# A change to a kernel

A Trainium2 kernel in raw Bass. Each change is traced through the code before it is run; then its result is given, and at the end why.

## The inputs

From the reference program:

~~~python
D_MODEL = 1024
BATCH = 1
SEQ = 512
DEPTH = 1
RW_HEADS = 16
RW_HEAD_DIM = 64
RW_WIDTH = RW_HEADS * RW_HEAD_DIM
LORA_DECAY = 64
LORA_AAA = 64
LORA_VRES = 32
LORA_GATE = 160
CONV_WIDTH = 1024
CONV_K = 3
MEM_LEN = 256
MEM_HEADS = 4
MEM_HEAD_DIM = D_MODEL // MEM_HEADS
N_GROUPS = 4
EXPERTS_PER_GROUP = 4
N_EXPERTS = N_GROUPS * EXPERTS_PER_GROUP
TOP_K_IN_GROUP = 2
D_EXPERT = 512
RMS_EPS = 1e-6
LNX_EPS = 64e-5
L2_EPS = 1e-12
RW_COLS = 3 * RW_WIDTH + LORA_DECAY + LORA_AAA + LORA_GATE
CONV_COLS = 3 * CONV_WIDTH
GATE_COLS = 2 * D_MODEL
IN_COLS = RW_COLS + CONV_COLS + GATE_COLS
kernel_name = "hybrid_rwkv7_shortconv_memxattn_hmoe"
~~~

The reference program's inputs, by name, type and shape:

~~~text
x: float32 [1, 512, 1024]
mem: float32 [1, 256, 1024]
norm_mix: float32 [1, 1024]
w_in: float32 [1, 1024, 8480]
mu_in: float32 [1, 3360]
w_vres_in: float32 [0, 1024, 32]
mu_vres: float32 [0, 32]
w0: float32 [1, 1024]
w_decay_up: float32 [1, 64, 1024]
a0: float32 [1, 1024]
w_aaa_up: float32 [1, 64, 1024]
w_gate_up: float32 [1, 160, 1024]
v0: float32 [0, 1024]
w_vres_up: float32 [0, 32, 1024]
k_k: float32 [1, 1024]
k_a: float32 [1, 1024]
r_k: float32 [1, 16, 64]
lnx_g: float32 [1, 1024]
lnx_b: float32 [1, 1024]
conv_w: float32 [1, 3, 1024]
gate_b: float32 [1, 2048]
w_br_a: float32 [1, 1024, 1024]
w_br_b: float32 [1, 1024, 1024]
w_mix_out: float32 [1, 1024, 1024]
norm_memq: float32 [1, 1024]
norm_memkv: float32 [1, 1024]
wq_mem: float32 [1, 1024, 1024]
wkv_mem: float32 [1, 1024, 2048]
wo_mem: float32 [1, 1024, 1024]
norm_ffn: float32 [1, 1024]
router_g: float32 [1, 1024, 4]
router_g_b: float32 [1, 4]
router_e: float32 [1, 1024, 16]
router_e_b: float32 [1, 16]
w_e_gate: float32 [1, 16, 1024, 512]
w_e_up: float32 [1, 16, 1024, 512]
w_e_down: float32 [1, 16, 512, 1024]
norm_f: float32 [1024]
~~~

## The kernel

This version passes the check below. Parts that the changes do not touch are left out, as marked.

~~~python
import concourse.bass as bass
from concourse import mybir
# ... lines 3 to 8 stand in the diff
P = 128
D = 1024
T = 512
KT = D // P
TT = T // P
HEADS, HD = 16, 64
PAIRS = HEADS // 2
C = 32
NCH = T // C
MEM = 256
MH, MHD = 4, 256
NG, EPG = 4, 4
NE = NG * EPG
DE = 512
SLOTS = P
RMS_EPS, LNX_EPS = 1e-6, 64e-5
EXP_M_HALF = 0.6065306597126334
RW_COLS = 3 * D + 64 + 64 + 160
CONV0 = RW_COLS
GATE0 = RW_COLS + 3 * D
class Steps:
    def __init__(self, eng, sem):
        self.eng, self.sem, self.n, self.i, self.per = eng, sem, 0, None, 0
    def value(self):
        return self.n if self.i is None else self.i * self.per + self.n
    def __call__(self, ins):
        ins.then_inc(self.sem, 1)
        self.n += 1
        self.eng.wait_ge(self.sem, self.value())
    def last(self, ins):
        ins.then_inc(self.sem, 1)
        self.n += 1
    def wait(self):
        self.eng.wait_ge(self.sem, self.value())
    def enter(self, i, per):
        self.i, self.per, self.base = i, per, self.n
    def leave(self, turns):
        assert self.n - self.base == self.per, (self.n - self.base, self.per)
        self.n, self.i = self.base + turns * self.per, None
def build_trunk(nc, x, mem, norm_mix, w_in, mu_in, w0, w_decay_up, a0, w_aaa_up, w_gate_up, k_k, k_a, r_k,
                lnx_g, lnx_b, conv_w, gate_b, w_br_a, w_br_b, w_mix_out, norm_memq, norm_memkv, wq_mem,
                wkv_mem, wo_mem, norm_ffn, router_g, router_g_b, router_e, router_e_b, w_e_gate, w_e_up,
                w_e_down, norm_f, out):
    whole = ExitStack()
    def dram(name, shape, dt=F32):
        return nc.dram_tensor(name, shape, dt).ap()
    x_scr = dram("x_scr", [P, KT, T])
    og_scr = dram("og_scr", [P, KT, T])
    ya_scr = dram("ya_scr", [P, KT, T])
# ... lines 58 to 63 stand in the diff
    tok_scr = dram("tok_scr", [NE * T, 1], I32)
    y_scr = dram("y_scr", [NE * T, D])
    with whole:
        class Area:
            parts = 0
            sems = []
# ... lines 70 to 78 left out
            def sb(self, name, shape, dt=F32):
                return self.stack.enter_context(nc.sbuf_tensor(f"{name}_{self.part}", shape, dt))
            def sem(self, name):
                sem = nc.alloc_semaphore(f"{name}_{self.part}")
                Area.sems.append(sem)
                return sem
        top = Area(whole)
        bank = [whole.enter_context(nc.psum_tensor(f"bank{i}", [P, 512], F32)) for i in range(8)]
        ident = top.sb("ident", [P, P])
        mean_ones = top.sb("mean_ones", [P, P])
# ... lines 89 to 91 left out
        eps_col = top.sb("eps_col", [P, 2])
# ... lines 93 to 95 left out
        def param(name, ap, n, tile):
            at = sum(r[2] for r in rows if r[3] == tile)
            rows.append((name, ap, n, tile, at))
            where[name] = tile * P + at
# ... lines 100 to 116 left out
        def col(name, j=0, n=1):
            at = where[name]
            return pcol[:, bass.ds(at + j, n)]
# ... lines 120 to 132 left out
        ring = ring_stack.enter_context(nc.sbuf_tensor("ring_rkv", [P, 2, KT, 512], F32))
        w_loaded = [w.sem("w_loaded0"), w.sem("w_loaded1")]
        def w_cols(c0, n):
            return w_in[0, :, bass.ds(c0, n)].rearrange("(k p) c -> p k c", p=P)
        with ExitStack() as s:
# ... lines 138 to 140 left out
            xT, sq, rstd = rkv[:, 8:16, :], rkv[:, 16:24, :], lq_flat[:, 0:T]
            const_step, consts, prow_clear, prow_in, x_in = map(a.sem, ("const_step", "consts", "prow_clear", "prow_in", "x_in"))
            pcol_T, x_T, x_out, sq_ok, mean_ok, dve_step, xn_ok, stored, std_ok = map(
# ... lines 144 to 146 left out
            def _(pool):
                step = Steps(pool, const_step)
                step(nc.gpsimd.memset(ident[:, :], 0.0))
                step(nc.gpsimd.affine_select(out=ident[:, :], in_=ident[:, :], compare_op=ALU.not_equal, fill=1.0,
                                             base=0, pattern=[[-1, P]], channel_multiplier=1))
                step(nc.gpsimd.memset(earlier[:, :], 0.0))
                step(nc.gpsimd.affine_select(out=earlier[:, :], in_=earlier[:, :], compare_op=ALU.is_ge, fill=1.0,
                                             base=0, pattern=[[-1, P]], channel_multiplier=1))
# ... lines 155 to 159 left out
            def _(sp):
                sp.dma_start(x_tok[:, :, :], x[0, :, :].rearrange("(i p) d -> p i d", p=P)).then_inc(x_in, 16)
                sp.wait_ge(prow_clear, 1)
                for name, ap, n, tile, at in rows:
                    sp.dma_start(prow[at:at + n, tile, :], ap).then_inc(prow_in, 16)
                sp.dma_start(prow[32:33, 1, 0:32], mu_in[0:1, 3328:3360]).then_inc(prow_in, 16)
                for u in range(2):
                    sp.dma_start(ring[:, u, :, :], w_cols(u * 512, 512)).then_inc(w_loaded[u], 16)
                sp.wait_ge(x_out, KT)
                sp.dma_start(x_scr, xT[:, :, :]).then_inc(stored, 16)
                sp.wait_ge(stored, 16)
# ... lines 171 to 190 left out
            def _(act):
                for k in range(KT):
                    act.wait_ge(x_T, k + 1)
                    nc.scalar.activation(xT[:, k, :], bank[k % 4][:, :], ACT.Copy).then_inc(x_out, 1)
                    nc.scalar.activation(sq[:, k, :], bank[k % 4][:, :], ACT.Square).then_inc(sq_ok, 1)
                act.wait_ge(dve_step, 5)
                nc.scalar.activation(rstd[:, :], rstd[:, :], ACT.Sqrt).then_inc(std_ok, 1)
# ... lines 198 to 216 left out
        with ExitStack() as s0:
            with ExitStack() as s:
# ... lines 219 to 276 left out
                def _(act):
                    with act.Fori(0, 6) as i:
                        for q in range(4):
                            act.wait_ge(mm_ok, i * 4 + q + 1)
                            nc.scalar.activation(rkv[:, bass.ds(i * 4 + q, 1), :], bank[q][:, :].rearrange("p (a t) -> p a t", a=1), ACT.Copy,
                                                 scale=one_minus_mu[:, bass.ds(i * 4 + q, 1)]).then_inc(part1, 1)
                    for q in range(3):
                        n = (P, P, 32)[q]
                        act.wait_ge(mm_ok, 24 + q + 1)
                        nc.scalar.activation(lora[0:n, q, :], bank[q][0:n, :], ACT.Copy,
                                             scale=one_minus_mu[0:n, 24 + q:25 + q]).then_inc(part1, 1)
# ... lines 288 to 318 left out
            with ExitStack() as s:
# ... lines 320 to 324 left out
                sq, kb, conv_x = ssq, w_log, conv_y
# ... lines 326 to 343 left out
                def _(sp):
                    def conv_weights(j, q):
                        src = (0, 2, 1)[q] * D + CONV0
# ... lines 347 to 379 left out
                def _(act):
                    with act.Fori(0, PAIRS) as j:
# ... lines 382 to 396 left out
                        nc.scalar.activation(ka[:, :], tile(aa, j), ACT.Identity, scale=col("k_a", j),
                                             bias=one_minus_ka[:, bass.ds(j, 1)]).then_inc(ka_ok, 1)
# ... lines 399 to 444 left out
                def _(dve):
# ... lines 446 to 451 left out
                    with dve.Fori(0, PAIRS) as j:
# ... lines 453 to 455 left out
                        nc.vector.tensor_tensor_scan(w_log[:, :], not_first[:, :], tile(decay, j), 0.0, ALU.mult, ALU.add).then_inc(wlog_ok, 1)
# ... lines 457 to 462 left out
                        nc.vector.scalar_tensor_tensor(out=rk[:, :], in0=r, scalar=col("r_k", j), in1=k, op0=ALU.mult, op1=ALU.mult).then_inc(rk_ok, 1)
                        dve.wait_ge(wcum_ok, j + 1)
                        lqj = lq[:, bass.ds(j, 1), :, :, :]
# ... lines 466 to 476 left out
                        nc.vector.tensor_copy(w_end[:, :, bass.ds(j, 1)], chunks(w_cum[:, :])[:, :, C - 1:C]).then_inc(wend_ok, 1)
# ... lines 478 to 483 left out
                        for g in range(2):
                            dve.wait_ge(sc_mm, 2 * j + g + 3)
                            nc.vector.tensor_tensor(sc[:, bass.ds(j, 1), 8 * g:8 * g + 8, :, :].rearrange("p j c a t -> p (j c) (a t)"),
# ... lines 487 to 490 left out
                        nc.vector.scalar_tensor_tensor(out=conv_y[:, :], in0=conv_u[:, 1:T + 1], scalar=col("conv_w", j + 8), in1=conv_y[:, :],
                                                       op0=ALU.mult, op1=ALU.add).then_inc(c2_ok, 1)
                        dve.wait_ge(c2_ok, j + 1)
                        nc.vector.scalar_tensor_tensor(out=conv_y[:, :], in0=conv_u[:, 0:T], scalar=col("conv_w", j), in1=conv_y[:, :],
                                                       op0=ALU.mult, op1=ALU.add).then_inc(c3_ok, 1)
                        dve.wait_ge(c3_ok, j + 1)
                        dve.wait_ge(cb_mm, j + 1)
                        nc.vector.tensor_tensor(conv_y[:, :], conv_y[:, :], bank[6][:, :], ALU.mult).then_inc(yb_ok, 1)
                        dve.wait_ge(yb_ok, j + 1)
                        dve.sem_inc(yb_free, 1)
        early.close()
        with ExitStack() as s:
# ... lines 503 to 520 stand in the diff
                dve.wait_ge(m_in, 16)
                for n in range(1, C - 1):
                    left, later = n, C - 1 - n
                    pr = prod[:, :, 0:left * later].rearrange("p h (j t) -> p h j t", j=left)
                    step(nc.vector.tensor_tensor(pr, inv[:, :, 0:n, n:n + 1].to_broadcast([P, 2, left, later]),
                                                 inv[:, :, n:n + 1, n + 1:C].to_broadcast([P, 2, left, later]), ALU.mult))
                    step(nc.vector.tensor_tensor(inv[:, :, 0:n, n + 1:C], inv[:, :, 0:n, n + 1:C], pr, ALU.add))
                flat_inv = inv[:, :, :, :].rearrange("p h s t -> p h (s t)")
                nc.vector.tensor_scalar(flat_inv[:, :, 0:C * C:C + 1], flat_inv[:, :, 0:C * C:C + 1], 1.0, None, ALU.add).then_inc(solved, 1)
        yT = rkv[:, 0:8, :]
        with ExitStack() as s:
# ... lines 532 to 541 left out
            gw_in = [a.sem(f"gw_in{n}") for n in range(4)]
            gate_out = [a.sem(f"gate_out{n}") for n in range(2)]
            g_mm, gate_ok = a.sem("g_mm"), a.sem("gate_ok")
            head_is = a.sb("head_is", [P, 2])
            (clear, spread, turned, tt_in0, tt_in1, q_mm, q_ok, u_mm, u_ok, s_mm, s_added, s_ok, y_mm, y_ok) = map(
                a.sem, ("clear", "spread", "turned", "tt_in0", "tt_in1", "q_mm", "q_ok", "u_mm", "u_ok", "s_mm", "s_added", "s_ok", "y_mm", "y_ok"))
# ... lines 548 to 575 left out
            def _(pool):
                for u in range(2):
                    nc.gpsimd.memset(ttx[u][:, :, :, :], 0.0)
                    nc.gpsimd.memset(lqx[u][:, :, :, :, :], 0.0)
                    nc.gpsimd.memset(lbx[u][:, :, :], 0.0)
                nc.gpsimd.memset(state[:, :, :], 0.0).then_inc(clear, 1)
            @block.scalar
            def _(act):
                act.wait_ge(clear, 2)
                def spread_chunk(c):
# ... lines 586 to 588 left out
                    for h in range(2):
                        hs = slice(HD * h, HD * h + HD)
                        nc.scalar.activation(lqx[x][hs, :, :, h, :], lq[hs, :, c, :, :], ACT.Copy).then_inc(spread, 1)
                        nc.scalar.activation(scx[x][:, :, :, h, :], sc[:, :, c, :, :], ACT.Copy,
                                             scale=head_is[:, h:h + 1]).then_inc(spread, 1)
# ... lines 594 to 610 left out
            def _(dve):
# ... lines 612 to 616 left out
                def turn_chunk(c):
# ... lines 618 to 620 left out
                    for h in range(2):
                        for half in range(2):
                            src = slice(HD * h + C * half, HD * h + C * half + C)
# ... lines 624 to 705 left out
        with ExitStack() as s:
# ... lines 707 to 717 left out
            def _(sp):
                sp.dma_start(og, og_scr).then_inc(og_in, 16)
                sp.dma_start(bonus, bonus_scr).then_inc(og_in, 16)
                sp.wait_ge(gated, KT)
                sp.dma_start(ya_scr, yT).then_inc(ya_out, 16)
                sp.wait_ge(ya_out, 16)
            @block.tensor
            def _(pe):
                for j in range(KT):
                    if j >= 4:
                        pe.wait_ge(centred, j - 3)
                    nc.tensor.matmul(bank[j % 4][:, :], head_ones[:, :], yT[:, j, :], start=True, stop=True).then_inc(mean_mm, 1)
                for j in range(KT):
                    pe.wait_ge(sq_ok, j + 1)
                    if j >= 4:
                        pe.wait_ge(rstd_ok, j - 3)
                    nc.tensor.matmul(bank[4 + j % 4][:, :], head_ones[:, :], y_sq[:, ts(j)], start=True, stop=True).then_inc(var_mm, 1)
            @block.vector
            def _(dve):
                for j in range(KT):
                    dve.wait_ge(mean_mm, j + 1)
                    nc.vector.scalar_tensor_tensor(out=yf[:, ts(j)], in0=bank[j % 4][:, :], scalar=-1.0 / HD, in1=yf[:, ts(j)],
                                                   op0=ALU.mult, op1=ALU.add).then_inc(centred, 1)
                dve.wait_ge(rstd_ok, KT + 1)
# ... lines 742 to 744 left out
                for j in range(KT):
                    dve.wait_ge(affine, j + 1)
                    nc.vector.tensor_tensor(yf[:, ts(j)], yf[:, ts(j)], bonus[:, ts(j)], ALU.add).then_inc(with_bonus, 1)
# ... lines 748 to 751 left out
            def _(act):
                for j in range(KT):
                    act.wait_ge(centred, j + 1)
                    nc.scalar.activation(y_sq[:, ts(j)], yf[:, ts(j)], ACT.Square).then_inc(sq_ok, 1)
                for j in range(KT):
                    act.wait_ge(var_mm, j + 1)
                    nc.scalar.activation(y_rstd[:, ts(j)], bank[4 + j % 4][:, :], ACT.Ln, scale=1.0 / HD, bias=eps_col[:, 1:2]).then_inc(rstd_ok, 1)
                act.wait_ge(rstd_ok, KT)
                nc.scalar.activation(y_rstd, y_rstd, ACT.Exp, scale=-0.5).then_inc(rstd_ok, 1)
                for j in range(KT):
                    act.wait_ge(scaled, j + 1)
                    nc.scalar.activation(yf[:, ts(j)], yf[:, ts(j)], ACT.Identity, scale=col("lnx_g", j), bias=col("lnx_b", j)).then_inc(affine, 1)
        wkv.close()
        dense = ExitStack()
        d = Area(dense)
        x2T = d.sb("x2T", [P, KT, T])
# ... lines 768 to 818 stand in the diff
                if i == 0 and h >= 1:
                    pe.wait_ge(S["pT_ok"], 2 * h)
                for m in range(2):
                    last = nc.tensor.transpose(bank[2 + m][:, i * P:(i + 1) * P], prob[:, n % 2, m * P:(m + 1) * P], ident[:, :])
                last.then_inc(S["p_T"], 1)
            def values(pe, h):
# ... lines 825 to 843 stand in the diff
                    dve.wait_ge(S["o_mm"], 2 * (h - 1))
                for m in range(2):
# ... lines 846 to 900 stand in the diff
                        if n >= 2:
                            pe.wait_ge(S["exp_ok"], n - 1)
                        for k in range(2):
                            last = nc.tensor.matmul(bank[n % 2][:, 0:MEM], qT[:, 2 * h + k, i * P:(i + 1) * P], kT[:, 2 * h + k, :],
                                                    start=(k == 0), stop=(k == 1))
                        last.then_inc(S["s_mm"], 1)
                        if n >= 1:
                            transpose_probs(pe, n - 1)
                        if i == 0 and h >= 1:
# ... lines 910 to 948 stand in the diff
                        act.wait_ge(S["nmax_ok"], n + 1)
                        if n >= 2:
                            act.wait_ge(S["p_T"], n - 1)
# ... lines 952 to 992 stand in the diff
                        dve.wait_ge(S["s_mm"], n + 1)
                        nc.vector.reduce_max(small[:, 3, n:n + 1], bank[n % 2][:, 0:MEM], AX.X).then_inc(S["max_ok"], 1)
                        dve.wait_ge(S["max_ok"], n + 1)
                        nc.vector.tensor_scalar(small[:, 0, n:n + 1], small[:, 3, n:n + 1], -(MHD ** -0.5), None, ALU.mult).then_inc(S["nmax_ok"], 1)
                        dve.wait_ge(S["exp_ok"], n + 1)
                        nc.vector.reciprocal(small[:, 2, n:n + 1], small[:, 1, n:n + 1]).then_inc(S["inv_ok"], 1)
                        dve.wait_ge(S["inv_ok"], n + 1)
# ... lines 1000 to 1009 stand in the diff
        Area.recycle()
        moe = d
        x2_tok = moe.sb("x2_tok", [P, TT, D])
        rows_i = moe.sb("rows_i", [P, TT, 2], I32)
        weight = moe.sb("weight", [P, TT, 2])
        most_i = moe.sb("most_i", [P, 1], I32)
# ... lines 1016 to 1019 left out
        wdn = [weights.sb(f"wd{u}", [P, DE // P, D]) for u in range(2)]
        gu_in = [weights.sem("gu_in0"), weights.sem("gu_in1")]
        dn_in = [weights.sem("dn_in0"), weights.sem("dn_in1")]
        def load_weights(sp, e, u):
            for dst, src in ((wg[u], w_e_gate), (wu[u], w_e_up)):
                sp.dma_start(dst[:, :, :], src[0, bass.ds(e, 1), :, :].rearrange("e (k p) f -> p (e k) f", p=P)).then_inc(gu_in[u], 16)
            sp.dma_start(wdn[u][:, :, :], w_e_down[0, bass.ds(e, 1), :, :].rearrange("e (k p) f -> p (e k) f", p=P)).then_inc(dn_in[u], 16)
        with ExitStack() as s:
            a = Area(s)
            hnT = a.sb("hnT", [P, KT, T])
            hn_tok = a.sb("hn_tok", [P, TT, D])
            sq = a.sb("sq", [P, KT, T])
            rstd = a.sb("rstd", [P, T])
# ... lines 1033 to 1036 left out
            base = a.sb("base", [P, NE])
# ... lines 1038 to 1052 left out
            names = ("router_in bias_in sq_ok mean_mm ms_ok std_ok rstd_ok hn_ok x_T hn_T x_tok_ok hn_tok_ok logit_mm small_step exp_in exp_ok chosen_ok place_mm "
                     "rows_ok hn_out zero_ok zeroed token_ok scattered consts pool_step").split()
            S = {n: a.sem(n) for n in names}
# ... lines 1056 to 1146 left out
                nc.vector.tensor_scalar(rstd[:, :], bank[4][:, :], RMS_EPS, None, ALU.add).then_inc(S["ms_ok"], 1)
# ... lines 1148 to 1240 left out
            def _(pool):
                pool.wait_ge(S["toks_in"], 16)
                for e in range(NE):
                    if e >= 2:
                        pool.wait_ge(S["xg_T"], 2 * (e - 1))
                    nc.gpsimd.indirect_dma_start(xg[e % 2][:, :], None, hn_scr, bass.IndirectOffsetOnAxis(ap=toks[:, e:e + 1], axis=0)).then_inc(xg_in[e % 2], 16)
# ... lines 1247 to 1345 left out
            def _(pool):
                with pool.If(overfull(pool)):
                    with pool.Fori(0, NE) as e:
                        for c in range(MORE):
                            pool.wait_ge(R["tok_in"], e * (16 * MORE) + 16 * (c + 1))
                            pool.sem_inc(S["toks_in"], 1)
                            nc.gpsimd.indirect_dma_start(xg[0][:, :], None, hn_scr, bass.IndirectOffsetOnAxis(ap=tok1[:, 0:1], axis=0)).then_inc(R["x_in"], 16)
# ... lines 1353 to 1377 left out
            def _(act):
                with act.If(overfull(act)):
                    with act.Fori(0, NE) as e:
                        for c in range(MORE):
                            m = e * MORE + (c + 1)
                            act.wait_ge(R["x_T"], m)
                            nc.scalar.activation(xgT[0][:, 0:4, :], bank[2][:, :].rearrange("p (k s) -> p k s", k=4), ACT.Copy)
                            nc.scalar.activation(xgT[0][:, 4:8, :], bank[3][:, :].rearrange("p (k s) -> p k s", k=4), ACT.Copy).then_inc(R["xT_ok"], 1)
                            act.wait_ge(R["gate_mm"], m)
                            nc.scalar.activation(silu[:, :], bank[0][:, :], ACT.Silu).then_inc(R["silu_ok"], 1)
# ... lines 1388 to 1413 left out
            def _(pool):
                def pick(written):
                    for i in range(TT):
                        for n in range(2):
                            nc.gpsimd.indirect_dma_start(picked[:, i, n, :], None, y_scr[0:written, :], bass.IndirectOffsetOnAxis(ap=rows_i[:, i, n:n + 1], axis=0)).then_inc(picked_in[i], 16)
                with pool.If(pool.value_load(most_i[0:1, 0:1], min_val=0, max_val=T) > SLOTS):
                    pick(NE * T)
                with pool.Else():
                    pick(NE * SLOTS)
# ... lines 1423 to 1441 left out
            def _(act):
                for i in range(TT):
                    act.wait_ge(S["added"], 2 * i + 2)
                    nc.scalar.activation(sqf[:, i, :], x2_tok[:, i, :], ACT.Square, accum_out=ssq[:, i:i + 1]).then_inc(S["ssq_ok"], 1)
                for i in range(TT):
                    act.wait_ge(S["mean_ok"], i + 1)
                    nc.scalar.activation(ssq[:, i:i + 1], ssq[:, i:i + 1], ACT.Sqrt).then_inc(S["std_ok"], 1)
            @block.sync
            def _(sp):
                sp.dma_start(gf[:, :], norm_f.unsqueeze(0).to_broadcast([P, D])).then_inc(S["gf_in"], 16)
                for i in range(TT):
                    sp.wait_ge(S["res_ok"], i + 1)
                    sp.dma_start(out[0, i * P:(i + 1) * P, :], res[:, i, :]).then_inc(S["out_ok"], 16)
                sp.wait_ge(S["out_ok"], 16 * TT)
# ... lines 1456 to 1475 left out
~~~

## The check

Each version is built for the chip and then run in the instruction-level simulator with its race detector on. The run must end, and the outputs must be finite and agree with the reference within bounds. A version can fail by a data race, a semaphore race, a deadlock, NaN or inf, wrong values, a read of memory that it has not written, or a refusal by the build. The simulator fills memory that was never written with NaN and refuses most reads of bytes that still belong to an earlier tile.

## Change 1, to the kernel above

~~~diff
--- before.py
+++ after.py
@@ -3,6 +3,7 @@
 from contextlib import ExitStack
 F32 = mybir.dt.float32
 I32 = mybir.dt.int32
+F32R = mybir.dt.float32r
 ALU = mybir.AluOpType
 ACT = mybir.ActivationFunctionType
 AX = mybir.AxisListType
@@ -58,6 +59,7 @@
     bonus_scr = dram("bonus_scr", [P, KT, T])
     yb_scr = dram("yb_scr", [P, KT, T])
     gates_scr = dram("gates_scr", [P, 2 * KT, T])
+    kv_scr = dram("kv_scr", [P, KT * MEM + 2 * D])
     m_scr = dram("m_scr", [PAIRS * NCH, 2, C, C])
     t_scr = dram("t_scr", [PAIRS * NCH, 2, C, C])
     hn_scr = dram("hn_scr", [T, D])
@@ -503,18 +505,86 @@
             a = Area(s)
             inv = a.sb("inv", [P, 2, C, C])
             prod = a.sb("prod", [P, 2, C * C // 4])
+            MG = 256
+            mem_w = a.sb("mem_w", [P, 2, KT, MG])
+            memT = a.sb("memT", [P, KT, MEM])
+            kv = a.sb("kv", [P, KT * MEM + 2 * D])
+            mem_rstd = a.sb("mem_rstd", [P, MEM])
+            mem_tok = kv[:, 0:2 * D].rearrange("p (i e) -> p i e", i=2)
+            mem_sq = kv[:, KT * MEM:2 * KT * MEM].rearrange("p (k t) -> p k t", k=KT)
             m_out, m_in, solve_step, solved, t_out = map(a.sem, ("m_out", "m_in", "solve_step", "solved", "t_out"))
+            (mem_in, mem_T, memT_ok, msq_ok, mean_mm, ln_ok, mrstd_ok, mn_ok, kv_mm, kv_out, kv_st) = map(
+                a.sem, ("mem_in", "mem_T", "memT_ok", "msq_ok", "mean_mm", "ln_ok", "mrstd_ok", "mn_ok", "kv_mm", "kv_out", "kv_st"))
+            mw_in = [a.sem("mw_in0"), a.sem("mw_in1")]
             block = s.enter_context(nc.Block())
             @block.sync
             def _(sp):
                 for h in range(2):
                     sp.dma_start(m_scr[:, h, :, :].rearrange("u s t -> s u t"),
                                  sc[C * h:C * h + C, :, :, 0, :].rearrange("s j c t -> s (j c) t")).then_inc(m_out, 16)
+                sp.dma_start(mem_tok, mem[0, :, :].rearrange("(i p) e -> p i e", p=P)).then_inc(mem_in, 16)
+                def load_mem_w(g):
+                    sp.dma_start(mem_w[:, g % 2, :, :], wkv_mem[0, :, g * MG:(g + 1) * MG].rearrange("(k p) c -> p k c", p=P)).then_inc(mw_in[g % 2], 16)
                 sp.wait_ge(m_out, 32)
                 sp.dma_start(inv[:, :, :, :], m_scr).then_inc(m_in, 16)
+                load_mem_w(0)
+                load_mem_w(1)
+                for g in range(2, 2 * D // MG):
+                    sp.wait_ge(kv_mm, 2 * (g - 1))
+                    load_mem_w(g)
                 sp.wait_ge(solved, 1)
                 sp.dma_start(t_scr, inv[:, :, :, :]).then_inc(t_out, 16)
+                sp.wait_ge(kv_out, 16)
+                sp.dma_start(kv_scr, kv[:, :]).then_inc(kv_st, 16)
                 sp.wait_ge(t_out, 16)
+                sp.wait_ge(kv_st, 16)
+            @block.tensor
+            def _(pe):
+                pe.wait_ge(mem_in, 16)
+                for k in range(KT):
+                    for i in range(2):
+                        last = nc.tensor.transpose(bank[k // 2][:, (k % 2) * MEM + i * P:(k % 2) * MEM + (i + 1) * P],
+                                                   mem_tok[:, i, k * P:(k + 1) * P], ident[:, :])
+                    last.then_inc(mem_T, 1)
+                for k in range(KT):
+                    pe.wait_ge(msq_ok, k + 1)
+                    last = nc.tensor.matmul(bank[4][:, 0:MEM], mean_ones[:, :], mem_sq[:, k, :], start=(k == 0), stop=(k == KT - 1))
+                last.then_inc(mean_mm, 1)
+                pe.wait_ge(mn_ok, KT)
+                for g in range(2 * D // MG):
+                    pe.wait_ge(mw_in[g % 2], 16 * (g // 2 + 1))
+                    for q in range(2):
+                        n = 2 * g + q
+                        if n >= 8:
+                            pe.wait_ge(kv_out, n - 7)
+                        for k in range(KT):
+                            if g < D // MG:
+                                lhs, rhs = mem_w[:, g % 2, k, q * P:(q + 1) * P], memT[:, k, :]
+                            else:
+                                lhs, rhs = memT[:, k, q * P:(q + 1) * P], mem_w[:, g % 2, k, :]
+                            last = nc.tensor.matmul(bank[n % 8][:, 0:MG], lhs, rhs, start=(k == 0), stop=(k == KT - 1))
+                        last.then_inc(kv_mm, 1)
+            @block.scalar
+            def _(act):
+                for k in range(KT):
+                    act.wait_ge(mem_T, 2 * (k // 2) + 2)
+                    half = bank[k // 2][:, (k % 2) * MEM:(k % 2) * MEM + MEM]
+                    nc.scalar.activation(mem_sq[:, k, :], half, ACT.Square).then_inc(msq_ok, 1)
+                    nc.scalar.activation(memT[:, k, :], half, ACT.Copy, scale=col("norm_memkv", k)).then_inc(memT_ok, 1)
+                act.wait_ge(mean_mm, 1)
+                nc.scalar.activation(mem_rstd[:, :], bank[4][:, 0:MEM], ACT.Ln, bias=eps_col[:, 0:1]).then_inc(ln_ok, 1)
+                act.wait_ge(ln_ok, 1)
+                nc.scalar.activation(mem_rstd[:, :], mem_rstd[:, :], ACT.Exp, scale=-0.5).then_inc(mrstd_ok, 1)
+                for n in range(16):
+                    at = n * MEM if n < KT else KT * MEM + (n % 2) * D + (n - KT) // 2 * MG
+                    act.wait_ge(kv_mm, n + 1)
+                    nc.scalar.activation(kv[:, at:at + MG], bank[n % 8][:, 0:MG], ACT.Copy).then_inc(kv_out, 1)
+            @block.gpsimd
+            def _(pool):
+                pool.wait_ge(mrstd_ok, 1)
+                for k in range(KT):
+                    pool.wait_ge(memT_ok, k + 1)
+                    nc.gpsimd.tensor_tensor(memT[:, k, :], memT[:, k, :], mem_rstd[:, :], ALU.mult).then_inc(mn_ok, 1)
             @block.vector
             def _(dve):
                 step = Steps(dve, solve_step)
@@ -768,51 +838,58 @@
         with ExitStack() as s:
             a = Area(s)
             xT = x2T
-            ring = a.sb("ring", [P, 2, KT, 512])
-            hq = a.sb("hq", [P, KT, T])
-            ya = a.sb("ya", [P, KT, T])
-            yb = a.sb("yb", [P, KT, T])
-            gates = a.sb("gates", [P, 16, T])
+            SLOT_TILES = 6
+            w_raw = a.sb("w_raw", [P, KT, 512])
+            w_hi = a.sb("w_hi", [P, SLOT_TILES, KT, P], F32R)
+            w_lo = a.sb("w_lo", [P, SLOT_TILES, KT, P], F32R)
+            act_hi = a.sb("act_hi", [P, KT, T], F32R)
+            act_lo = a.sb("act_lo", [P, KT, T], F32R)
+            yb_hi = a.sb("yb_hi", [P, KT, T], F32R)
+            yb_lo = a.sb("yb_lo", [P, KT, T], F32R)
+            gates = a.sb("gates", [P, KT, T])
             merged = a.sb("merged", [P, KT, T])
-            kT = a.sb("kT", [P, KT, MEM])
-            vm = a.sb("vm", [P, 2, D])
-            memT = a.sb("memT", [P, KT, MEM])
+            pT = a.sb("pT", [P, 2, 2, T])
             rstd = a.sb("rstd", [P, T])
             prob = a.sb("prob", [P, 2, MEM])
-            pT = a.sb("pT", [P, 2, 2, T])
             small = a.sb("small", [P, 4, 16])
-            qT, oT, sq = ya, yb, gates[:, 0:8, :]
-            mem_tok = pT[:, :, :, :].rearrange("p a b t -> p (a b t)").rearrange("p (i e) -> p i e", i=2)
-            names = ("ya_in yb_in gates_in x_in mem_in tile_mm tile_out mem_T memT_ok sq_ok mean_mm ms_ok std_ok "
-                     "rstd_ok mn_ok hq_ok gb_ok br_ok s_mm max_ok nmax_ok exp_ok inv_ok p_ok p_T pT_ok o_mm o_out").split()
+            ya, hq, qT, sq, yb = merged, merged, merged, gates, x2T
+            kv = gates[:, :, :].rearrange("p k t -> p (k t)")
+            kT = kv[:, 0:KT * MEM].rearrange("p (k t) -> p k t", k=KT)
+            vm = kv[:, KT * MEM:KT * MEM + 2 * D].rearrange("p (m e) -> p m e", m=2)
+            names = ("ya_in yb_in gates_in gates_in0 gates_in1 x_in kv_in tile_mm tile_out w_hi_ok w_lo_ok a_hi_ok a_lo_ok sq_ok mean_mm ms_ok std_ok "
+                     "rstd_ok hq_ok br_ok s_mm max_ok nmax_ok exp_ok inv_ok p_ok p_T pT_ok o_mm").split()
             S = {n: a.sem(n) for n in names}
-            w_loaded = [a.sem("w_loaded0"), a.sem("w_loaded1")]
-            MEMK, MEMV, BRA, BRB, MIX, WQ, WO = 0, 2, 4, 6, 8, 10, 12
+            w_loaded = a.sem("w_loaded")
+            BRA, BRB, MIX, WQ, WO = 0, 2, 4, 6, 8
+            MATRICES = (w_br_a, w_br_b, w_mix_out, wq_mem, wo_mem)
             block = s.enter_context(nc.Block())
             mm, outn = S["tile_mm"], S["tile_out"]
             @block.sync
             def _(sp):
-                sp.dma_start(mem_tok, mem[0, :, :].rearrange("(i p) e -> p i e", p=P)).then_inc(S["mem_in"], 16)
+                sp.dma_start(ya[:, :, :], ya_scr).then_inc(S["ya_in"], 16)
                 sp.sem_inc(mm, 8)
-                def load(g, slot, dst, src):
-                    sp.wait_ge(mm, 4 * g + 4)
-                    sp.dma_start(dst, src).then_inc(w_loaded[slot], 16)
-                def pairs_of_groups(base, turns, src):
-                    with sp.Fori(0, turns) as i:
+                for g in range(10):
+                    if g >= 1:
+                        sp.wait_ge(S["w_lo_ok"], 4 * g)
+                    sp.dma_start(w_raw[:, :, :], MATRICES[g // 2][0, :, (g % 2) * 512:(g % 2) * 512 + 512].rearrange("(k p) c -> p k c", p=P)
+                                 ).then_inc(w_loaded, 16)
+                    if g == BRA:
+                        sp.dma_start(gates[:, :, :], gates_scr[:, 0:KT, :]).then_inc(S["gates_in"], 16)
+                        sp.dma_start(yb[:, :, :], yb_scr).then_inc(S["yb_in"], 16)
+                    if g == BRB:
+                        sp.wait_ge(S["a_lo_ok"], 16)
+                        sp.dma_start(xT[:, :, :], x_scr).then_inc(S["x_in"], 16)
+                    if g == BRB + 1:
                         for u in range(2):
-                            load(i * 2 + (base + u), u, ring[:, u, :, :], src(i * 1024 + 512 * u).rearrange("(k p) c -> p k c", p=P))
-                pairs_of_groups(MEMK, 1, lambda c: wkv_mem[0, :, bass.ds(c, 512)])
-                sp.dma_start(ya[:, :, :], ya_scr).then_inc(S["ya_in"], 16)
-                sp.dma_start(yb[:, :, :], yb_scr).then_inc(S["yb_in"], 16)
-                sp.dma_start(gates[:, :, :], gates_scr).then_inc(S["gates_in"], 16)
-                sp.dma_start(xT[:, :, :], x_scr).then_inc(S["x_in"], 16)
-                pairs_of_groups(MEMV, 1, lambda c: wkv_mem[0, :, bass.ds(c + D, 512)])
-                for base, wt in ((BRA, w_br_a), (BRB, w_br_b), (MIX, w_mix_out), (WQ, wq_mem), (WO, wo_mem)):
-                    pairs_of_groups(base, 1, lambda c: wt[0, :, bass.ds(c, 512)])
-            def loaded(g):
-                return 16 * (g // 2 + 1)
+                            sp.wait_ge(outn, 4 * (BRA + u) + 12)
+                            sp.dma_start(gates[:, 4 * u:4 * u + 4, :], gates_scr[:, KT + 4 * u:KT + 4 * u + 4, :]).then_inc(S[f"gates_in{u}"], 16)
+                    if g == WQ + 1:
+                        sp.wait_ge(S["mean_mm"], 1)
+                        sp.dma_start(kv, kv_scr).then_inc(S["kv_in"], 16)
             def bk(g, q):
                 return bank[(g % 2) * 4 + q]
+            HI_OF = {BRA: act_hi, BRB: yb_hi, MIX: act_hi, WQ: act_hi, WO: act_hi}
+            LO_OF = {BRA: act_lo, BRB: yb_lo, MIX: act_lo, WQ: act_lo, WO: act_lo}
             def transpose_probs(pe, n):
                 h, i = divmod(n, TT)
                 pe.wait_ge(S["p_ok"], n + 1)
@@ -825,19 +902,11 @@
                 pe.wait_ge(S["pT_ok"], 2 * h + 2)
                 for e in range(2):
                     if h >= 2:
-                        pe.wait_ge(S["o_out"], 2 * (h - 2) + e + 1)
+                        pe.wait_ge(S["a_lo_ok"], 4 * 8 + 2 * (h - 2) + e + 1)
                     for m in range(2):
                         last = nc.tensor.matmul(bank[4 + 2 * (h % 2) + e][:, :], vm[:, m, h * MHD + e * P:h * MHD + (e + 1) * P],
                                                 pT[:, h % 2, m, :], start=(m == 0), stop=(m == 1))
                     last.then_inc(S["o_mm"], 1)
-            def squares_mem(act):
-                for k in range(KT):
-                    act.wait_ge(S["memT_ok"], k + 1)
-                    nc.scalar.activation(merged[:, k, 0:MEM], memT[:, k, :], ACT.Square).then_inc(S["sq_ok"], 1)
-            def out_copy(act, h):
-                for e in range(2):
-                    act.wait_ge(S["o_mm"], 2 * h + e + 1)
-                    nc.scalar.activation(oT[:, 2 * h + e, :], bank[4 + 2 * (h % 2) + e][:, :], ACT.Copy).then_inc(S["o_out"], 1)
             def probs_copy(dve, h):
                 dve.wait_ge(S["p_T"], TT * (h + 1))
                 if h >= 2:
@@ -846,55 +915,30 @@
                     nc.vector.tensor_copy(pT[:, h % 2, m, :], bank[2 + m][:, :]).then_inc(S["pT_ok"], 1)
             @block.tensor
             def _(pe):
-                def group(g, act, n=T):
-                    u = g % 2
-                    pe.wait_ge(w_loaded[u], loaded(g))
+                def group(g):
+                    hi, lo = HI_OF[g - g % 2], LO_OF[g - g % 2]
                     pe.wait_ge(outn, 4 * g + 4)
                     for q in range(4):
+                        pe.wait_ge(S["w_lo_ok"], 4 * g + q + 1)
+                        n = (4 * g + q) % SLOT_TILES
                         for k in range(KT):
-                            last = nc.tensor.matmul(bk(g, q)[:, 0:n], ring[:, u, k, q * P:(q + 1) * P], act[:, k, :],
-                                                    start=(k == 0), stop=(k == KT - 1))
+                            if q == 0:
+                                pe.wait_ge(S["a_lo_ok"], 8 * (g // 2) + k + 1)
+                            nc.tensor.matmul(bk(g, q)[:, :], w_hi[:, n, k, :], hi[:, k, :], start=(k == 0), stop=False)
+                            nc.tensor.matmul(bk(g, q)[:, :], w_hi[:, n, k, :], lo[:, k, :], start=False, stop=False)
+                            last = nc.tensor.matmul(bk(g, q)[:, :], w_lo[:, n, k, :], hi[:, k, :], start=False, stop=(k == KT - 1))
                         last.then_inc(mm, 1)
-                def mean_square(b, src, n, at):
-                    for k in range(KT):
-                        pe.wait_ge(S["sq_ok"], at + k + 1)
-                        last = nc.tensor.matmul(b[:, 0:n], mean_ones[:, :], src[:, k, 0:n], start=(k == 0), stop=(k == KT - 1))
-                    last.then_inc(S["mean_mm"], 1)
-                pe.wait_ge(S["mem_in"], 16)
-                pe.wait_ge(outn, 4 * MEMK + 8)
-                for k in range(KT):
-                    for i in range(2):
-                        last = nc.tensor.transpose(bank[k // 2][:, (k % 2) * MEM + i * P:(k % 2) * MEM + (i + 1) * P],
-                                                   mem_tok[:, i, k * P:(k + 1) * P], ident[:, :])
-                    last.then_inc(S["mem_T"], 1)
-                mean_square(bank[4], merged, MEM, 0)
-                pe.wait_ge(S["mn_ok"], KT)
+                for g in range(MIX + 2):
+                    group(g)
+                pe.wait_ge(outn, 4 * MIX + 16)
+                for k in range(KT):
+                    pe.wait_ge(S["sq_ok"], k + 1)
+                    last = nc.tensor.matmul(bank[0][:, :], mean_ones[:, :], sq[:, k, :], start=(k == 0), stop=(k == KT - 1))
+                last.then_inc(S["mean_mm"], 1)
                 for u in range(2):
-                    group(MEMK + u, memT, MEM)
-                for u in range(2):
-                    g = MEMV + u
-                    pe.wait_ge(w_loaded[u], loaded(g))
-                    pe.wait_ge(outn, 4 * g + 4)
-                    for m in range(2):
-                        for k in range(KT):
-                            last = nc.tensor.matmul(bk(g, m)[:, :], memT[:, k, m * P:(m + 1) * P], ring[:, u, k, :],
-                                                    start=(k == 0), stop=(k == KT - 1))
-                        last.then_inc(mm, (1, 3)[m])
-                pe.wait_ge(S["ya_in"], 16)
-                for u in range(2):
-                    group(BRA + u, ya)
-                pe.wait_ge(S["yb_in"], 16)
-                for u in range(2):
-                    group(BRB + u, yb)
-                pe.wait_ge(S["br_ok"], KT)
-                for u in range(2):
-                    group(MIX + u, merged)
-                pe.wait_ge(outn, 4 * MIX + 16)
-                mean_square(bank[0], sq, T, KT)
-                pe.wait_ge(S["hq_ok"], KT)
-                for u in range(2):
-                    group(WQ + u, hq)
+                    group(WQ + u)
                 pe.wait_ge(outn, 4 * WQ + 16)
+                pe.wait_ge(S["kv_in"], 16)
                 for h in range(MH):
                     for i in range(TT):
                         n = h * TT + i
@@ -910,39 +954,58 @@
                             values(pe, h - 1)
                 transpose_probs(pe, MH * TT - 1)
                 values(pe, MH - 1)
-                pe.wait_ge(S["o_out"], 2 * MH)
+                pe.wait_ge(S["a_lo_ok"], 5 * 8)
                 for u in range(2):
-                    group(WO + u, oT)
+                    group(WO + u)
             @block.scalar
             def _(act):
-                def squares(src, n, wait):
-                    for k in range(KT):
-                        act.wait_ge(*wait(k))
-                        nc.scalar.activation(sq[:, k, 0:n], src[:, k, 0:n], ACT.Square).then_inc(S["sq_ok"], 1)
+                def high_weights(g, tiles=range(4)):
+                    act.wait_ge(w_loaded, 16 * (g + 1))
+                    for q in tiles:
+                        n = 4 * g + q
+                        if n >= SLOT_TILES:
+                            act.wait_ge(mm, 8 + n - SLOT_TILES + 1)
+                        nc.scalar.activation(w_hi[:, n % SLOT_TILES, :, :], w_raw[:, :, q * P:(q + 1) * P], ACT.Copy).then_inc(S["w_hi_ok"], 1)
+                def high(dst, src, k):
+                    nc.scalar.activation(dst[:, k, :], src[:, k, :], ACT.Copy).then_inc(S["a_hi_ok"], 1)
+                def high_values(h):
+                    for e in range(2):
+                        act.wait_ge(S["o_mm"], 2 * h + e + 1)
+                        nc.scalar.activation(act_hi[:, 2 * h + e, :], bank[4 + 2 * (h % 2) + e][:, :], ACT.Copy).then_inc(S["a_hi_ok"], 1)
                 act.sem_inc(outn, 8)
-                for k in range(KT):
-                    act.wait_ge(S["mem_T"], 2 * (k // 2) + 2)
-                    nc.scalar.activation(memT[:, k, :], bank[k // 2][:, (k % 2) * MEM:(k % 2) * MEM + MEM], ACT.Copy).then_inc(S["memT_ok"], 1)
-                squares_mem(act)
-                act.wait_ge(S["ms_ok"], 1)
-                nc.scalar.activation(rstd[:, 0:MEM], rstd[:, 0:MEM], ACT.Sqrt).then_inc(S["std_ok"], 1)
-                act.wait_ge(outn, 4 * MEMK + 8)
+                act.wait_ge(S["ya_in"], 16)
+                for k in range(KT):
+                    high(act_hi, ya, k)
+                high_weights(BRA)
+                high_weights(BRA + 1)
+                act.wait_ge(S["yb_in"], 16)
+                for k in range(KT):
+                    high(yb_hi, yb, k)
+                high_weights(BRB)
+                high_weights(BRB + 1)
                 for u in range(2):
                     for q in range(4):
-                        act.wait_ge(mm, 4 * (MEMK + u) + q + 9)
-                        nc.scalar.activation(kT[:, 4 * u + q, :], bank[4 * u + q][:, 0:MEM], ACT.Copy).then_inc(outn, 1)
+                        act.wait_ge(S["br_ok"], 4 * u + q + 1)
+                        high(act_hi, merged, 4 * u + q)
+                    high_weights(MIX + u)
                 for u in range(2):
-                    for m in range(2):
-                        act.wait_ge(mm, 4 * (MEMV + u) + (9, 12)[m])
-                        nc.scalar.activation(vm[:, m, u * 512:(u + 1) * 512], bank[4 * u + m][:, :], ACT.Copy).then_inc(outn, (1, 3)[m])
-                squares(x2T, T, lambda k: (outn, 4 * MIX + 9 + k))
-                act.wait_ge(S["ms_ok"], 2)
+                    for q in range(4):
+                        act.wait_ge(outn, 4 * (MIX + u) + q + 9)
+                        nc.scalar.activation(sq[:, 4 * u + q, :], x2T[:, 4 * u + q, :], ACT.Square).then_inc(S["sq_ok"], 1)
+                    if u == 0:
+                        high_weights(WQ)
+                act.wait_ge(S["ms_ok"], 1)
                 nc.scalar.activation(rstd[:, :], rstd[:, :], ACT.Sqrt).then_inc(S["std_ok"], 1)
-                act.wait_ge(outn, 4 * WQ + 8)
+                for k in range(KT):
+                    act.wait_ge(S["hq_ok"], k + 1)
+                    high(act_hi, hq, k)
+                high_weights(WQ + 1)
                 for u in range(2):
                     for q in range(4):
                         act.wait_ge(mm, 4 * (WQ + u) + q + 9)
                         nc.scalar.activation(qT[:, 4 * u + q, :], bank[4 * u + q][:, :], ACT.Copy).then_inc(outn, 1)
+                    if u == 0:
+                        high_weights(WO)
                 for h in range(MH):
                     for i in range(TT):
                         n = h * TT + i
@@ -952,41 +1015,69 @@
                         nc.scalar.activation(prob[:, n % 2, :], bank[n % 2][:, 0:MEM], ACT.Exp, bias=small[:, 0, n:n + 1], scale=MHD ** -0.5,
                                              accum_out=small[:, 1, n:n + 1]).then_inc(S["exp_ok"], 1)
                         if i == 2 and h >= 1:
-                            out_copy(act, h - 1)
-                out_copy(act, MH - 1)
+                            high_values(h - 1)
+                        if i == 3 and h == 1:
+                            high_weights(WO + 1, (0, 1))
+                high_values(MH - 1)
+                high_weights(WO + 1, (2, 3))
             @block.vector
             def _(dve):
-                def rms(at, b, n, g, src, dst, done):
-                    dve.wait_ge(S["mean_mm"], at)
-                    nc.vector.tensor_scalar(rstd[:, 0:n], b[:, 0:n], RMS_EPS, None, ALU.add).then_inc(S["ms_ok"], 1)
-                    dve.wait_ge(S["std_ok"], at)
-                    nc.vector.reciprocal(rstd[:, 0:n], rstd[:, 0:n]).then_inc(S["rstd_ok"], 1)
-                    dve.wait_ge(S["rstd_ok"], at)
-                    for k in range(KT):
-                        nc.vector.scalar_tensor_tensor(out=dst[:, k, 0:n], in0=src[:, k, 0:n], scalar=col(g, k), in1=rstd[:, 0:n],
-                                                       op0=ALU.mult, op1=ALU.mult).then_inc(done, 1)
-                dve.wait_ge(S["sq_ok"], KT)
-                rms(1, bank[4], MEM, "norm_memkv", memT, memT, S["mn_ok"])
+                def low_weights(g, tiles=range(4)):
+                    for q in tiles:
+                        n = 4 * g + q
+                        dve.wait_ge(S["w_hi_ok"], n + 1)
+                        nc.vector.tensor_tensor(w_lo[:, n % SLOT_TILES, :, :], w_raw[:, :, q * P:(q + 1) * P],
+                                                w_hi[:, n % SLOT_TILES, :, :].bitcast(F32), ALU.subtract).then_inc(S["w_lo_ok"], 1)
+                def low(phase, dst, src, hi, k):
+                    dve.wait_ge(S["a_hi_ok"], 8 * phase + k + 1)
+                    nc.vector.tensor_tensor(dst[:, k, :], src, hi[:, k, :].bitcast(F32), ALU.subtract).then_inc(S["a_lo_ok"], 1)
+                def low_values(h):
+                    for e in range(2):
+                        low(4, act_lo, bank[4 + 2 * (h % 2) + e][:, :], act_hi, 2 * h + e)
+                for k in range(KT):
+                    low(0, act_lo, ya[:, k, :], act_hi, k)
+                low_weights(BRA)
+                low_weights(BRA + 1)
+                for k in range(KT):
+                    low(1, yb_lo, yb[:, k, :], yb_hi, k)
                 dve.wait_ge(S["gates_in"], 16)
-                dve.wait_ge(outn, 4 * BRA + 8)
+                dve.wait_ge(outn, 8)
                 for u in range(2):
                     for q in range(4):
                         dve.wait_ge(mm, 4 * (BRA + u) + q + 9)
                         nc.vector.tensor_tensor(merged[:, 4 * u + q, :], bank[4 * u + q][:, :], gates[:, 4 * u + q, :], ALU.mult).then_inc(outn, 1)
+                    low_weights(BRB + u)
                 for u in range(2):
+                    dve.wait_ge(S[f"gates_in{u}"], 16)
                     for q in range(4):
                         j = 4 * u + q
                         dve.wait_ge(mm, 4 * (BRB + u) + q + 9)
-                        nc.vector.tensor_tensor(gates[:, 8 + j, :], bank[4 * u + q][:, :], gates[:, 8 + j, :], ALU.mult).then_inc(outn, 1)
+                        nc.vector.tensor_tensor(gates[:, j, :], bank[4 * u + q][:, :], gates[:, j, :], ALU.mult).then_inc(outn, 1)
                         dve.wait_ge(outn, 4 * (BRB + u) + q + 9)
-                        nc.vector.tensor_tensor(merged[:, j, :], merged[:, j, :], gates[:, 8 + j, :], ALU.add).then_inc(S["br_ok"], 1)
+                        nc.vector.tensor_tensor(merged[:, j, :], merged[:, j, :], gates[:, j, :], ALU.add).then_inc(S["br_ok"], 1)
+                        low(2, act_lo, merged[:, j, :], act_hi, j)
+                    low_weights(MIX + u)
                 dve.wait_ge(S["x_in"], 16)
                 for u in range(2):
                     for q in range(4):
                         j = 4 * u + q
                         dve.wait_ge(mm, 4 * (MIX + u) + q + 9)
                         nc.vector.tensor_tensor(xT[:, j, :], xT[:, j, :], bank[4 * u + q][:, :], ALU.add).then_inc(outn, 1)
-                rms(2, bank[0], T, "norm_memq", xT, hq, S["hq_ok"])
+                    if u == 0:
+                        low_weights(WQ)
+                dve.wait_ge(S["mean_mm"], 1)
+                nc.vector.tensor_scalar(rstd[:, :], bank[0][:, :], RMS_EPS, None, ALU.add).then_inc(S["ms_ok"], 1)
+                dve.wait_ge(S["std_ok"], 1)
+                nc.vector.reciprocal(rstd[:, :], rstd[:, :]).then_inc(S["rstd_ok"], 1)
+                dve.wait_ge(S["rstd_ok"], 1)
+                for k in range(KT):
+                    nc.vector.scalar_tensor_tensor(out=hq[:, k, :], in0=xT[:, k, :], scalar=col("norm_memq", k), in1=rstd[:, :],
+                                                   op0=ALU.mult, op1=ALU.mult).then_inc(S["hq_ok"], 1)
+                    if k >= 1:
+                        low(3, act_lo, hq[:, k - 1, :], act_hi, k - 1)
+                low(3, act_lo, hq[:, KT - 1, :], act_hi, KT - 1)
+                low_weights(WQ + 1)
+                low_weights(WO)
                 for h in range(MH):
                     for i in range(TT):
                         n = h * TT + i
@@ -1000,10 +1091,17 @@
                         nc.vector.tensor_scalar(prob[:, n % 2, :], prob[:, n % 2, :], small[:, 2, n:n + 1], None, ALU.mult).then_inc(S["p_ok"], 1)
                         if i == 0 and h >= 1:
                             probs_copy(dve, h - 1)
+                        if i == 2 and h >= 1:
+                            low_values(h - 1)
+                        if i == 3 and h == 1:
+                            low_weights(WO + 1, (0, 1))
                 probs_copy(dve, MH - 1)
+                low_values(MH - 1)
                 dve.wait_ge(outn, 4 * WO + 8)
                 for u in range(2):
                     for q in range(4):
+                        if u == 0 and q == 2:
+                            low_weights(WO + 1, (2, 3))
                         j = 4 * u + q
                         dve.wait_ge(mm, 4 * (WO + u) + q + 9)
                         nc.vector.tensor_tensor(xT[:, j, :], xT[:, j, :], bank[4 * u + q][:, :], ALU.add).then_inc(outn, 1)
~~~

### Trace

1. The diff, in order.
 - `F32R` is added, and DRAM gains `kv_scr` [128, 4096].
 - The solve block gains mem_w, memT, kv and mem_rstd, the views mem_tok and mem_sq, eleven semaphores plus mw_in0 and mw_in1, and code on sync, PE, ACT and Pool. All eight banks are used.
 - The dense block drops ring, hq, ya, yb, kT, vm and memT as buffers. It gains w_raw, six-slot w_hi and w_lo, act_hi, act_lo, yb_hi and yb_lo, with aliases onto merged, gates and x2T.
 - Sync, PE, ACT and DVE are rewritten around w_hi_ok, w_lo_ok, a_hi_ok and a_lo_ok. Each matmul becomes three float32r products.

2. Solve views. kv holds 8*256 + 2048 = 4096 columns. mem_tok is 0:2048 and mem_sq is 2048:4096, so ACT's squares miss the tokens. Does ACT's first `kv[:, at:at + MG]` hit tokens still being transposed? It waits `kv_mm`, PE passed `mn_ok` 8 first, and mn_ok rests on all eight memT copies made after the transposes. Output n=8 starts at column 2048, over mem_sq, whose readers on PE precede kv_mm. Closed.

3. Solve banks. Transposes fill banks 0-3, two k per bank, and ACT waits `2 * (k // 2) + 2`, so the pair in a bank is complete. The mean goes to bank 4. Could projection n=4 overwrite bank 4 before Ln reads it? PE waits mn_ok 8, Pool waits mrstd_ok, and ACT reaches that after ln_ok. Trip n=8 reuses bank 0 with kv_out >= 1; n=15 reuses bank 7 with kv_out >= 8. Both match.

4. Solve weights. Load g=2 waits kv_mm 2 (both tiles of g=0); g=7 waits 12 (through g=5). PE's mw_in waits run 16,16,32,...,64, with one load per slot in flight. `solved` is waited only after these loads, and DVE does not depend on them, so there is no cycle. For g=4..7 the operands swap; n=15 lands at 2048 + 1024 + 768 = 3840..4095, which is the later `vm` layout. Pool multiplies memT by mem_rstd, both SBUF float32, which Pool can access. The fill of eps_col column 0 is in omitted lines.

5. Space. The dense allocations are w_raw 16, w_hi and w_lo 48, four activation buffers 64, gates and merged 32, pT 8, rstd 2, prob 2, small 0.25, and x2T 16: about 188 KiB against 180 before. The Trainium skill's SBUF page gives about 208 KiB usable, and the visible top tiles are small. The solve block grows by 41 KiB; the total of its neighbours cannot be formed from the printed lines, though `early.close()` comes just before it.

6. Weight slots. Tile t is done at mm = 8 + t + 1. `high_weights` waits `8 + n - SLOT_TILES + 1`, tile n-6: n=6 waits 9, n=39 waits 42 (tile 33). DVE writes w_lo after w_hi_ok, so it inherits this. w_raw load g waits w_lo_ok 4g, so both readers of group g-1 are done. Is sync's `sp.sem_inc(mm, 8)` ordered before PE's increments? It precedes the first w_raw load, which leads through w_loaded, w_hi_ok and w_lo_ok to PE. Yes.

7. Deadlock, start: tiles 6 and 7 wait for matmuls 0 and 1, which need w_lo_ok 1, 2 and a_lo_ok 8. DVE issues those first. Tiles 12-15 wait for matmuls 6-9; matmul 8 needs outn 12, supplied by BRA's first four evacuations. DVE runs those before `low_weights(BRB + 1)`. Sync after load 3 waits outn 12 and 16, both DVE steps preceding that call too.

8. Deadlock, middle and end: tiles 20-23 wait for matmuls 14-17; matmul 16 needs a_lo_ok through 24, and DVE has issued all eight lows of phase 2 before `low_weights(MIX + 1)`. Tiles 28-31 need matmuls 24, 25, which need a_lo_ok 32, before `low_weights(WQ + 1)`. Tiles 38, 39 need matmuls 32, 33; DVE evacuates those two before asking for w_hi_ok 39. No cycle.

9. Aliases. merged starts as ya; BRA evacuations write it after the ya highs and lows. yb sits in x2T; x's load waits a_lo_ok 16, after both yb readers. Gates' second half replaces 0:4 after outn 12 and 4:8 after 16. sq overwrites gates after ACT has waited br_ok 8. kv overwrites sq after mean_mm 1, when every square has been read. hq and then qT take merged: qT's write waits on mm for WQ, which waited a_lo_ok 32, so DVE's reads of hq are done.

10. act_hi and act_lo reuse. Phase 2 writes follow mm of BRB tiles, after BRA on PE; the Trainium skill's TensorE page says MATMULs complete in program order. Phase 3 follows mean_mm, after MIX. Phase 4 follows o_mm, after WQ. Counts: a_hi_ok reaches 32 after four phases, and `low(4, ...)` waits 33 to 40.

11. Banks in the dense block. Could WQ write bank 0 while DVE reads the mean, since outn 28 is already met? The k=0 wait on a_lo_ok 25 comes before the first matmul and follows hq, which follows that read. Could WO groups 8 and 9 meet readers of banks 0-7, with outn already 40? a_lo_ok 40 follows the last probs_copy and the last low_values. In low_values, DVE reads a bank only after a_hi_ok, so ACT has finished there. `values` for h=2 waits a_lo_ok 33 and 34, freeing banks 4 and 5.

12. outn has two writers. ACT adds 8; DVE waits 8 before its own increments. ACT's WQ increments follow its wait on outn 32, the last of MIX; DVE waits 40 before WO. The writers never overlap.

13. Values. hi*hi + hi*lo + lo*hi drops only lo*lo. `start` is set only on the first of 24 matmuls and `stop` only on the last, one group per bank. Both matmul operands are F32R and are written by ACT or DVE as F32R; the subtract reads hi bitcast to F32. The Trainium skill gives no rounding detail for float32r, but the residual is taken from the stored hi value.

14. No removed semaphore name remains in printed code. The riskiest new access is WO's write over banks 4-7 with outn already satisfied, closed by `pe.wait_ge(S["a_lo_ok"], 5 * 8)`. The residual risk is solve-block space and float32r handling by the builder. The forecast is a pass.

Verdict before the run: it passes the check (chance of passing: 80 in 100).

### Result

The version passed the check.

## Why change 1 passed

A near version failed with a semaphore race:

~~~text
SemaphoreRace: DVE (I-5347) waits for semaphore $222 gates_in_10 >= 32, which can be met by SP (I-3778) (incremented it to 32) and also by SP (I-3780) (incremented it to 48): on hardware the wait may pass after either.
~~~

From that version to this one:

~~~diff
--- before.py
+++ after.py
@@ -857,5 +857,5 @@
             kT = kv[:, 0:KT * MEM].rearrange("p (k t) -> p k t", k=KT)
             vm = kv[:, KT * MEM:KT * MEM + 2 * D].rearrange("p (m e) -> p m e", m=2)
-            names = ("ya_in yb_in gates_in x_in kv_in tile_mm tile_out w_hi_ok w_lo_ok a_hi_ok a_lo_ok sq_ok mean_mm ms_ok std_ok "
+            names = ("ya_in yb_in gates_in gates_in0 gates_in1 x_in kv_in tile_mm tile_out w_hi_ok w_lo_ok a_hi_ok a_lo_ok sq_ok mean_mm ms_ok std_ok "
                      "rstd_ok hq_ok br_ok s_mm max_ok nmax_ok exp_ok inv_ok p_ok p_T pT_ok o_mm").split()
             S = {n: a.sem(n) for n in names}
@@ -883,5 +883,5 @@
                         for u in range(2):
                             sp.wait_ge(outn, 4 * (BRA + u) + 12)
-                            sp.dma_start(gates[:, 4 * u:4 * u + 4, :], gates_scr[:, KT + 4 * u:KT + 4 * u + 4, :]).then_inc(S["gates_in"], 16)
+                            sp.dma_start(gates[:, 4 * u:4 * u + 4, :], gates_scr[:, KT + 4 * u:KT + 4 * u + 4, :]).then_inc(S[f"gates_in{u}"], 16)
                     if g == WQ + 1:
                         sp.wait_ge(S["mean_mm"], 1)
@@ -1049,5 +1049,5 @@
                     low_weights(BRB + u)
                 for u in range(2):
-                    dve.wait_ge(S["gates_in"], 16 * (u + 2))
+                    dve.wait_ge(S[f"gates_in{u}"], 16)
                     for q in range(4):
                         j = 4 * u + q
~~~

The place that could most easily have broken is the reload of `gates`. At `g == BRB + 1`, sync waits `outn` 12 and starts the load of tiles 0:4. It then waits `outn` 16 and starts the load of tiles 4:8. Those waits prove only that DVE has finished with the old first-half gates. Nothing between the two loads waits for the first to land, so both can be in flight.

In the near version both loads raised `gates_in`, which already stood at 16, and DVE waited `16 * (u + 2)`. For u = 0 that is 32. The message names this: DVE's wait for `gates_in_10 >= 32` can be met by SP (I-3778) or by SP (I-3780). DVE could multiply by a half that had not landed.

The passing version gives each load its own semaphore through `S[f"gates_in{u}"]`, and DVE waits 16 on it. Each of the three gate semaphores then receives one load, and only that load can meet its wait.

The rule that decides the case comes from the message. The Trainium skill's DMA page supports it: two DMAs in flight on one semaphore can fill each other's count, so each in-flight slot needs its own. The near version was not run on a chip.

`w_loaded` may stay single, because load g waits `w_lo_ok` 4g, which requires load g-1 to have landed.

The trace in hindsight. Step 1 is too wide where it says that each matmul becomes three float32r products: only the projections in `group` do, while the mean, score and value matmuls stay single. The trace reached a pass, but not through the riskiest place. Step 9 checked when the second gates are written, `outn` 12 and 16, both of which recount correctly. No step asked whether DVE's waits on the two loads could be met by the wrong load, and `gates_in0` and `gates_in1` are never named. Step 14 chose the WO write over banks 4-7 instead; its closing line holds.

Steps 6 to 8 carry the slot and deadlock argument, and their counts hold. The pass settles, for the build and the simulator, the open doubts about solve-block space and float32r handling. Step 4 left the fill of `eps_col` to omitted lines, and step 5 could not total the solve block.

To carry over. When a change reloads a buffer in parts with several DMAs, check whether two of them can be in flight on one semaphore: a wait for the first part's count is safe only if no later load can supply it.
